# A change to a kernel

A Trainium2 kernel in raw Bass. Each change is traced through the code before it is run; then its result is given, and at the end why.

## The inputs

From the reference program:

~~~python
D_MODEL = 1024
BATCH = 1
SEQ = 512
DEPTH = 2
MEM_LEN = 256
SB_HEADS = 8
SB_HEAD_DIM = 64
SB_WIDTH = SB_HEADS * SB_HEAD_DIM
SB_BLOCK = 128
GDN_HEADS = 4
GDN_HEAD_DIM = 128
GDN_WIDTH = GDN_HEADS * GDN_HEAD_DIM
GDN_CHUNK = 64
CONV_WIDTH = 4
MIX_WIDTH = SB_WIDTH + GDN_WIDTH
OFF_SB = 3 * SB_WIDTH
OFF_GQKV = OFF_SB + 3 * GDN_WIDTH
OFF_GZ = OFF_GQKV + GDN_WIDTH
OFF_GA = OFF_GZ + GDN_HEADS
N_IN = OFF_GA + GDN_HEADS
XATTN_HEADS = 4
XATTN_HEAD_DIM = D_MODEL // XATTN_HEADS
D_FF = 2816
RMS_EPS = 1e-6
L2_EPS = 1e-6
F32 = jnp.float32
HEAD_DIM = 64
D_MIX = D_MODEL
N_HEADS_FOX = D_MIX // (2 * HEAD_DIM)
N_HEADS_DIL = D_MIX // (2 * HEAD_DIM)
D_FOX = N_HEADS_FOX * HEAD_DIM
D_DIL = N_HEADS_DIL * HEAD_DIM
N_IN_2 = 4 * D_FOX + N_HEADS_FOX + 4 * D_DIL
PLE_DIM = 256
ROPE_THETA = 500000.0
ROPE_DIM = HEAD_DIM // 4
DILATED_PATTERNS = ((128, 1), (512, 4), (2048, 16))
BLOCK = 128
EPS = 1e-6
NEG = -1e30
FORGET_BIAS_INIT = 3.0
_drawn_inputs = setup_inputs
def setup_inputs(seed=0):
    out = dict(first_inputs(seed))
    for name, value in second_inputs(seed + 1).items():
        if name != "x":
            out[name + "_2"] = value
    return out
def setup_inputs(seed=0):
    import zlib
    import numpy as np
    out = dict(_drawn_inputs(seed))
    spreads = {}
    factors = {'ffn1_norm': 4.939,
     'sb_out_norm': 4.295,
     'gdn_out_norm': 6.884,
     'xattn_norm': 8.0,
     'mem_norm': 8.0,
     'ffn2_norm': 7.545,
     'final_norm': 3.119,
     'norm_g_2': 3.229,
     'b_f_2': 47.808,
     'qk_norm_g_2': 5.925,
     'ple_norm_g_2': 12.395}
    for name, (base, spread) in spreads.items():
        noise = np.random.default_rng([zlib.crc32(name.encode()), seed]).standard_normal(out[name].shape)
        drawn = base * np.exp(spread * noise) if base else spread * noise
        out[name] = jnp.asarray(drawn.astype(out[name].dtype))
    for name, factor in factors.items():
        out[name] = (out[name] * factor).astype(out[name].dtype)
    return out
~~~

## The kernel

This version passes the check below. Parts that the changes do not touch are left out, as marked.

~~~python
import numpy as np
import concourse.bass as bass
from concourse import mybir
F32 = mybir.dt.float32
F32R = mybir.dt.float32r
I32 = mybir.dt.int32
ALU = mybir.AluOpType
ACT = mybir.ActivationFunctionType
AX = mybir.AxisListType
P = 128
D = 1024
S = 512
M = 256
DEPTH = 2
# ... lines 15 to 28 left out
HALF = P // 2
# ... lines 30 to 121 left out
class Kernel:
    RAWS, HIGHS, BANKS = 3, 2, 4
    PARTS = (4, 2)
    def __init__(self, nc, slabs):
        self.nc, self.slabs = nc, slabs
# ... lines 127 to 155 left out
        self.hi_ready = nc.alloc_semaphore("slab_hi_ready")
        self.split_done = nc.alloc_semaphore("slab_split")
        self.slab_used = nc.alloc_semaphore("slab_used")
        self.half_done = nc.alloc_semaphore("half_done")
        self.bank_free = nc.alloc_semaphore("bank_free")
# ... lines 161 to 189 left out
    def clear(self):
        counting = [*self.loaded, self.hi_ready, self.split_done, self.slab_used, self.half_done,
# ... lines 192 to 221 left out
    def first_high(self, act, g, q):
# ... lines 223 to 225 left out
        self.nc.scalar.activation(self.wh[:, g, t], self.raw[:, g, t], ACT.Copy) \
            .then_inc(self.hi_ready if part is None else self.first_hi[0], 1)
    def first_low(self, dve, g, q):
        part, a, b = self.first_parts(g)[q]
        t = slice(a * 2 * P, b * 2 * P)
        dve.wait_ge(*((self.hi_ready, g + 1) if part is None else (self.first_hi[0], self.first_hi[1] + part + 1)))
# ... lines 232 to 247 left out
    def high(self, act, g):
        if g < len(self.order):
            w = self.order[g][1]
            act.wait_ge(self.loaded[g % self.RAWS], 16 * (g // self.RAWS + (g % self.RAWS > 0)))
            if g >= self.HIGHS:
                act.wait_ge(self.slab_used, g - self.HIGHS + 1)
            self.nc.scalar.activation(self.wh[:, g % self.HIGHS, 0:w], self.raw[:, g % self.RAWS, 0:w],
                                      ACT.Copy).then_inc(self.hi_ready, 1)
    def low(self, dve, g):
        if g < len(self.order):
            w = self.order[g][1]
            dve.wait_ge(self.hi_ready, g + 1)
            self.nc.vector.tensor_tensor(self.wl[:, g % self.RAWS, 0:w], self.raw[:, g % self.RAWS, 0:w],
                                         self.wh[:, g % self.HIGHS, 0:w].bitcast(F32), ALU.subtract) \
                .then_inc(self.split_done, 1)
# ... lines 263 to 275 left out
    def low_half(self, dve, g, half):
        w = self.order[g][1] // 2
        t = slice(half * w, (half + 1) * w)
        dve.wait_ge(self.hi_ready, g + 1)
# ... lines 280 to 297 left out
    def scalar(self, act):
        pass
    def vector(self, dve):
        pass
# ... lines 302 to 325 left out
class NextX:
# ... lines 327 to 334 left out
    def high(self, act, c):
        k = self.k
        k.nc.scalar.activation(self.x[0][:, c, :], k.h[:, c, :], ACT.Copy, scale=self.gain[:, c:c + 1]) \
            .then_inc(k.xh_ready, 1)
# ... lines 339 to 344 left out
    def scalar(self, act, c):
        if self.x is not None:
            self.high(act, c)
        self.square(act, c)
    def low(self, dve, c):
        k = self.k
        dve.wait_ge(k.xh_ready, self.x0 + c + 1)
        k.nc.vector.scalar_tensor_tensor(out=self.x[1][:, c, :], in0=k.h[:, c, :], scalar=self.gain[:, c:c + 1],
                                         in1=self.x[0][:, c, :].bitcast(F32), op0=ALU.mult, op1=ALU.subtract) \
            .then_inc(k.x_ready, 1)
# ... lines 355 to 361 left out
    def vector(self, dve, c):
        if self.x is not None:
            self.low(dve, c)
        self.add(dve, c)
class Norm:
# ... lines 367 to 380 left out
    def norm_scalar(self, act):
# ... lines 382 to 388 left out
        last = nc.scalar.activation(k.rstd[:], k.rstd[:], ACT.Exp, scale=-0.5)
        if self.columns:
            act.wait_ge(k.rstd_log, self.log0 + 2)
            last = nc.scalar.activation(k.rcol[:], k.rcol[:], ACT.Exp, scale=-0.5)
        last.then_inc(k.rstd_ready, 1)
# ... lines 394 to 400 left out
    def scalar(self, act, s):
        pass
    def vector(self, dve, s):
        pass
# ... lines 405 to 410 left out
    def vector(self, dve):
        self.k.nc.vector.tensor_tensor(self.k.fold[:], self.k.fin[:], self.gain, ALU.mult).then_inc(self.made.sem, 1)
        dve.wait_ge(*self.made.at(1))
    def scalar(self, act):
        act.wait_ge(*self.made.at(1))
# ... lines 416 to 421 left out
    def scalar(self, act, c):
        super().scalar(act, c)
        k = self.k
        if c >= 3:
            act.wait_ge(*self.added.at(c - 2))
        k.nc.scalar.activation(self.sum2[:] if c == 0 else self.sq2[:, c % 2, :], k.h[:, c, :], ACT.Square,
                               scale=k.fin[:, c:c + 1]).then_inc(self.squared.sem, 1)
    def vector(self, dve, c):
        super().vector(dve, c)
        if c >= 1:
            dve.wait_ge(*self.squared.at(c + 1))
            if c >= 2:
                dve.wait_ge(*self.added.at(c - 1))
            self.k.nc.vector.tensor_tensor(self.sum2[:], self.sum2[:], self.sq2[:, c % 2, :], ALU.add) \
                .then_inc(self.added.sem, 1)
class FoldedNorm(Side):
    FIRST = 8
    def __init__(self, k, x):
# ... lines 440 to 442 left out
        self.first, self.logs = k.sq[:, 0, :], k.sq[:, 1, :]
# ... lines 444 to 456 left out
    def norm_scalar(self, act):
# ... lines 458 to 465 left out
        nc.scalar.activation(self.first, self.logs, ACT.Exp, scale=-0.5).then_inc(self.scaled.sem, 1)
# ... lines 467 to 481 left out
    def vector(self, dve, s):
        k, c = self.k, s - self.FIRST
        if c == 0:
            dve.wait_ge(*self.scaled.at(5))
        if 0 <= c < KC:
            k.nc.vector.scalar_tensor_tensor(out=k.h[:, c, :], in0=k.h[:, c, :], scalar=k.fin[:, c:c + 1],
                                             in1=self.first, op0=ALU.mult, op1=ALU.mult)
class Run:
    def __init__(self, slabs, at, width, moving, evac, kind="pair", extra=None, before=None):
        self.slabs, self.at, self.width, self.moving, self.evac = slabs, at, width, moving, evac
        self.kind, self.extra, self.before = kind, extra, before
# ... lines 493 to 495 left out
class Project(Stage):
    def __init__(self, k, runs, x=None, norm=None, sides=(), first=False):
        self.k, self.x, self.norm, self.sides, self.first = k, x, norm, list(sides), first
        self.split_later = False
        for side in self.sides:
            side.of = self
        self.slabs = [(r, i) for r in runs for i in range(r.slabs)]
        self.g0 = k.claim("slab", len(self.slabs))
        self.jobs = []
        for s, (r, i) in enumerate(self.slabs):
            k.order.append((r.at + i - i % 2, r.width, i % 2) if r.kind == "wide" else (r.at + i, r.width))
            ends = (k.slab_used, self.g0 + s + 1)
            if r.kind == "deep":
                made = [ends] if i % 2 else []
            elif r.kind == "wide":
                made = [*((k.half_done, k.claim("half") + 1) for n in range(r.moving[2] // P - 1)), ends] if i % 2 else []
            elif r.kind == "tokens" and r.moving[2] == M:
# ... lines 513 to 519 left out
        for jobs in self.jobs[s:]:
# ... lines 521 to 530 left out
            side.gpsimd(pool)
    def scalar(self, act):
        for s, (r, i) in enumerate(self.slabs):
            for side in self.sides:
                side.scalar(act, s)
            if s == 0 and self.norm is not None:
# ... lines 537 to 546 stand in the diff
            for side in self.sides:
                side.vector(dve, s)
            for n, job in enumerate(self.jobs[s]):
                if s == 0 and n == 0 and self.norm is not None:
                    self.norm.norm_vector(dve)
                dve.wait_ge(job.sem, job.value)
# ... lines 553 to 562 stand in the diff
            for side in self.sides:
                side.tensor(pe, s)
            early = self.first and s < len(k.PARTS)
            if not early:
                pe.wait_ge(k.split_done, self.g0 + s + 1)
            if r.before is not None:
                r.before(pe, i)
            for job in self.jobs[s] if r.kind != "wide" else ():
# ... lines 571 to 573 left out
            if r.kind == "pair":
                self.pair(pe, r, s, fresh, early)
            elif r.kind == "tokens":
                self.tokens(pe, r, s)
            elif r.kind == "wide":
                self.wide(pe, r, s, i)
            elif r.kind == "deep":
                self.deep(pe, r, s, i)
            else:
                self.gate(pe, r, s, fresh, i)
            if s == 0 and self.norm is not None and not self.first:
                self.norm.norm_tensor(pe)
    def pair(self, pe, r, s, fresh, early):
# ... lines 587 to 591 left out
        if fresh:
            for i in range(KC):
# ... lines 594 to 596 left out
                first, last = product(0, i), product(1, i)
        else:
            for i in range(KC):
                if early:
                    k.first_ready(pe, s, i)
                first = product(0, i)
            if early:
                self.norm.norm_tensor(pe)
            for i in range(KC):
                last = product(1, i)
        first.then_inc(k.half_done, 1)
        last.then_inc(k.slab_used, 1)
# ... lines 609 to 624 left out
        jobs, second = self.jobs[s + 1 - i % 2], i % 2
# ... lines 626 to 637 left out
    def deep(self, pe, r, s, i):
# ... lines 639 to 649 left out
    def gate(self, pe, r, s, fresh, i):
# ... lines 651 to 653 left out
        jobs = self.jobs[s]
        def plain(out, t):
# ... lines 656 to 664 left out
        if r.evac.last(i):
            gate(k.ps[:, jobs[0].bank, :]).then_inc(jobs[0].sem, 1)
            for half, (out, t) in enumerate(r.evac.halves(k, jobs)):
                mm = plain(out, t)
# ... lines 669 to 671 left out
        else:
            plain(k.ps[:, jobs[0].bank, :], slice(0, S)).then_inc(jobs[0].sem, 1)
# ... lines 674 to 677 left out
    def scalar(self, k, act, jobs, n, i):
        pass
# ... lines 680 to 684 left out
    def scalar(self, k, act, jobs, n, i):
        if self.then is not None:
            act.wait_ge(k.bank_free, jobs[n].n + 1)
            a = self.dest[:, 2 * i + n, 0:self.cols]
            k.nc.scalar.activation(a, a, self.then)
    def vector(self, k, dve, jobs, n, i):
        to, of = self.dest[:, 2 * i + n, 0:self.cols], k.ps[:, jobs[n].bank, 0:self.cols]
        if self.scale is None:
            ins = k.nc.vector.tensor_tensor(to, of, self.rows[:], ALU.mult)
        else:
            ins = k.nc.vector.scalar_tensor_tensor(out=to, in0=of, scalar=self.scale, in1=self.rows[:],
                                                   op0=ALU.mult, op1=ALU.mult)
        ins.then_inc(k.bank_free, 1)
# ... lines 698 to 700 left out
    def vector(self, k, dve, jobs, n, i):
        of = k.ps[:, jobs[n].bank, :].rearrange("p (t c) -> p t c", c=2 * P)
        to = self.dest[:, 2 * n:2 * n + 2, i * 2 * P:(i + 1) * 2 * P]
        r = self.columns[:, 2 * n:2 * n + 2].unsqueeze(2).broadcast_to([P, 2, 2 * P])
        ins = k.nc.vector.tensor_tensor(to, of, r, ALU.mult)
        ins.then_inc(k.bank_free, 1)
# ... lines 707 to 709 left out
    def vector(self, k, dve, jobs, n, i):
        to = self.dest[:, n, i // 2 * S:(i // 2 + 1) * S]
        k.nc.vector.tensor_scalar(to, k.ps[:, jobs[n].bank, :], self.columns[:, n:n + 1], None, ALU.mult) \
            .then_inc(k.bank_free, 1)
class AddOut(Evacuation):
    def __init__(self, scale, next_x):
        self.scale, self.next_x = scale, next_x
    def chunk(self, jobs, n, i):
        return 2 * i + n if len(jobs) == 2 else i // 2
    def vector(self, k, dve, jobs, n, i):
        h = k.h[:, self.chunk(jobs, n, i), :]
        k.nc.vector.scalar_tensor_tensor(out=h, in0=k.ps[:, jobs[n].bank, :], scalar=self.scale, in1=h,
                                         op0=ALU.mult, op1=ALU.add).then_inc(k.bank_free, 1)
    def scalar(self, k, act, jobs, n, i):
        act.wait_ge(k.bank_free, jobs[n].n + 1)
        self.next_x.scalar(act, self.chunk(jobs, n, i))
    def finish(self, k, dve, jobs, n, i):
        self.next_x.vector(dve, self.chunk(jobs, n, i))
# ... lines 728 to 733 left out
    def vector(self, k, dve, jobs, n, i):
        to = (self.silu, self.hid)[n][:, i % 2, :]
        k.nc.vector.tensor_tensor(to, k.ps[:, jobs[n].bank, :], k.rstd[:], ALU.mult).then_inc(k.bank_free, 1)
    def scalar(self, k, act, jobs, n, i):
        if n == 0:
            act.wait_ge(k.bank_free, jobs[0].n + 1)
            a = self.silu[:, i % 2, :]
            k.nc.scalar.activation(a, a, ACT.Silu).then_inc(k.act_done, 1)
        else:
            act.wait_ge(k.hid_ready, self.n0 + i + 1)
            k.nc.scalar.activation(self.hh[:, i, :], self.hid[:, i % 2, :], ACT.Copy).then_inc(k.hh_ready, 1)
# ... lines 745 to 754 left out
class GateOut(Evacuation):
    SPARE = 4
    def __init__(self, next_x, gate, product):
        self.next_x, self.gate, self.product = next_x, gate, product
    def claim(self, k):
        self.a0, self.g0 = k.claim("act", KC), k.claim("gated", KC)
        if self.next_x is None:
            self.half_ready = k.claim("half") + 1
            self.mixed0 = k.claim("gated", 2)
    def last(self, i):
        return self.next_x is None and i == KC - 1
# ... lines 766 to 768 left out
    def vector(self, k, dve, jobs, n, i):
        if n == (0 if self.last(i) else 1):
            k.nc.vector.tensor_tensor(self.gate[:, i % 2, :], k.ps[:, jobs[n].bank, :], k.rstd[:], ALU.mult) \
                .then_inc(k.gated, 1)
            if self.last(i):
                dve.wait_ge(k.act_done, self.a0 + i + 1)
                dve.wait_ge(k.half_done, self.half_ready)
                self.mix_half(k, dve, jobs, i, 0)
# ... lines 777 to 782 left out
    def scalar(self, k, act, jobs, n, i):
        if n != (0 if self.last(i) else 1):
            return
        act.wait_ge(k.gated, self.g0 + i + 1)
        a = self.gate[:, i % 2, :]
        k.nc.scalar.activation(a, a, ACT.Sigmoid).then_inc(k.act_done, 1)
        if self.next_x is not None:
            act.wait_ge(k.bank_free, jobs[1].n + 1)
            self.next_x.scalar(act, i)
    def finish(self, k, dve, jobs, n, i):
        if n == 0:
            return
        if self.last(i):
            self.mix_half(k, dve, jobs, i, 1)
            return
        h, a = k.h[:, i, :], self.product[:, i % 2, :]
        dve.wait_ge(k.act_done, self.a0 + i + 1)
        k.nc.vector.tensor_tensor(a, self.gate[:, i % 2, :], k.ps[:, jobs[0].bank, :], ALU.mult) \
            .then_inc(k.bank_free, 1)
        dve.wait_ge(k.bank_free, jobs[0].n + 1)
        k.nc.vector.tensor_tensor(h, h, a, ALU.add).then_inc(k.bank_free, 1)
# ... lines 804 to 810 stand in the diff
    def sync(self, sp):
        k, (xT, fin, con, par1, par2) = self.k, self.sources
        rows = xT.rearrange("(c p) s -> c p s", p=P)
        k.first_load(sp, 0)
        sp.dma_start(k.par1[:, 0, :], par1[0]).then_inc(k.params_in, 16)
# ... lines 816 to 830 left out
    def scalar(self, act):
        k = self.k
        for q in range(k.PARTS[0]):
            k.first_high(act, 0, q)
            if q == 0:
                act.wait_ge(k.params_in, 16)
            for c in self.chunks(q):
                act.wait_ge(self.x_in[c], 16 if c % len(self.chunks(q)) else 32)
                self.x.high(act, c)
        for q in range(k.PARTS[1]):
            k.first_high(act, 1, q)
        for c in range(KC):
            self.x.square(act, c)
        k.high(act, 2)
    def vector(self, dve):
        k = self.k
        k.nc.vector.memset(k.ones[:], 1.0).then_inc(k.ones_set, 1)
        for q in range(k.PARTS[0]):
            k.first_low(dve, 0, q)
            if q == 0:
                dve.wait_ge(k.params_in, 16)
            for c in self.chunks(q):
                self.x.low(dve, c)
        for q in range(k.PARTS[1]):
            k.first_low(dve, 1, q)
        for c in range(KC):
            self.x.add(dve, c)
        k.low(dve, 2)
    def tensor(self, pe):
        k = self.k
        pe.wait_ge(k.ones_set, 1)
        for n in range(self.WARM):
# ... lines 863 to 868 left out
    def scalar(self, act):
        act.wait_ge(self.k.const_in, self.landed)
    def vector(self, dve):
        dve.wait_ge(self.k.const_in, self.landed)
    def tensor(self, pe):
        pe.wait_ge(self.k.const_in, self.landed)
class Store(Stage):
    def __init__(self, k, out, gated):
        self.k, self.out, self.jobs, self.last = k, out, [jobs[1] for jobs in gated.jobs], gated.jobs[-1]
    def sync(self, sp):
# ... lines 879 to 882 left out
        for half in range(2):
            t = slice(half * S // 2, (half + 1) * S // 2)
            sp.wait_ge(k.bank_free, self.last[half].n + 1)
# ... lines 886 to 893 left out
class HeadNorm(Side):
    PAIRS, BUFFERS = 4, 3
    def __init__(self, k, jobs, sq, tables, at):
        self.k, self.jobs, self.sq, self.tables = k, jobs, sq, tables
# ... lines 898 to 903 left out
        self.hi_ready, self.lo_ready = Signal(k, "sb_soft_hi", 8), Signal(k, "sb_soft_lo", 8)
# ... lines 905 to 923 left out
    def low(self, p):
        return self.sq_lo[p % self.BUFFERS][:]
    def turns(self, p):
        return sum(1 for q in range(p + 1) if self.jobs[q // self.PAIRS][3] is not None)
    def scalar(self, act, s):
# ... lines 929 to 934 left out
        for p, a, job, is_q in self.due(s, 1):
# ... lines 936 to 942 left out
            nc.scalar.activation(self.sq_hi[:], self.buf(p), ACT.Copy).then_inc(self.hi_ready.sem, 1)
# ... lines 944 to 950 left out
    def tensor(self, pe, s):
        nc, ps = self.k.nc, self.k.ps
        for p, a, job, is_q in self.due(s, 2):
# ... lines 954 to 956 left out
            for c in range(2):
                nc.tensor.matmul(ps[:, 4 + c, :], self.tables.heads[:], self.sq_hi[:, c, :], start=True, stop=False)
                mm = nc.tensor.matmul(ps[:, 4 + c, :], self.tables.heads[:], self.low(p)[:, c, :],
# ... lines 960 to 984 left out
    def vector(self, dve, s):
        nc, ps = self.k.nc, self.k.ps
        self.by_sine(dve, s)
        self.by_cosine(dve, s)
        for p, t, a, job in self.turned(s, 3):
            dve.wait_ge(*self.turn_hi_ready.at(t))
            nc.vector.tensor_tensor(self.turn_lo[:], a, self.turn_hi[:].bitcast(F32), ALU.subtract) \
              .then_inc(self.turn_lo_ready.sem, 1)
        for p, a, job, is_q in self.due(s, 1):
            dve.wait_ge(*self.hi_ready.at(p + 1))
            nc.vector.tensor_tensor(self.low(p), self.buf(p), self.sq_hi[:].bitcast(F32), ALU.subtract) \
              .then_inc(self.lo_ready.sem, 1)
        for p, a, job, is_q in self.due(s, 2):
            dve.wait_ge(*self.rstd_ready.at(p + 1))
            ins = nc.vector.scalar_tensor_tensor(out=a, in0=a, scalar=job[2][0 if is_q else 1],
                                                 in1=self.buf(p), op0=ALU.mult, op1=ALU.mult)
            ins.then_inc(self.normed.sem, 1)
            if job[3] is None:
                dve.wait_ge(*self.normed.at(p + 1))
                dve.sem_inc(self.done.sem, 1)
# ... lines 1005 to 1021 left out
    def vector(self, dve, s):
        nc = self.k.nc
        if s == 0:
            dve.wait_ge(*self.zeroed.at(1))
            nc.vector.tensor_tensor(self.scaled[:, :, 0:8], self.w, self.gain[:, 0:KC].unsqueeze(2).broadcast_to([P, KC, 8]),
                                    ALU.mult).then_inc(self.weights_ready.sem, 1)
        elif s == 2:
            dve.wait_ge(*self.ready.at(1))
            nc.vector.tensor_tensor(self.rows[:], self.k.ps[:, 6, :], self.k.rstd[:], ALU.mult) \
              .then_inc(self.rows_ready.sem, 1)
        elif s == 4:
            dve.wait_ge(*self.turned_ready.at(1))
            nc.vector.tensor_copy(self.out[:], self.turned).then_inc(self.copied.sem, 1)
# ... lines 1035 to 1050 left out
class ForgetGates(Side):
# ... lines 1052 to 1061 left out
    def scalar(self, act, s):
        nc, e = self.k.nc, self.e
        if s == 5:
            act.wait_ge(*self.prepared.at(1))
            nc.scalar.activation(e[:], e[:], ACT.Exp).then_inc(self.logs.sem, 1)
            act.wait_ge(*self.logs.at(1))
            nc.scalar.activation(e[:], e[:], ACT.Ln, bias=1.0).then_inc(self.logs.sem, 1)
    def vector(self, dve, s):
# ... lines 1070 to 1085 left out
        elif s == 7:
# ... lines 1087 to 1091 left out
            for at in (32, 96):
                low = slice(at, at + 32)
                chain(nc.vector.tensor_tensor(to[low], sums[low], to[low].bitcast(F32), ALU.subtract))
# ... lines 1095 to 1103 left out
class SplitInput(Side):
    def __init__(self, k, src, hi, lo, buf, after):
        self.k, self.src, self.hi, self.lo, self.buf, self.after = k, src, hi, lo, buf, after
        self.landed = Signal(k, "splitinput_landed", 16)
        self.hi_ready = Signal(k, "splitinput_hi_ready", 1)
# ... lines 1109 to 1111 left out
    def scalar(self, act, s):
        if s == 1:
            act.wait_ge(*self.landed.at(16))
            self.k.nc.scalar.activation(self.hi[:], self.buf[:], ACT.Copy).then_inc(self.hi_ready.sem, 1)
    def vector(self, dve, s):
        if s == 1:
            dve.wait_ge(*self.hi_ready.at(1))
            self.k.nc.vector.tensor_tensor(self.lo[:], self.buf[:], self.hi[:].bitcast(F32), ALU.subtract)
Z_COLS = 1280
KEY_AT = ({0: 0, 1: 512, 3: 896, 2: 1024}, {2: 1280, 0: 1536, 1: 2048, 3: 2432})
ITEMS = (("o", 0), ("q", 0), ("q", 1), ("q", 2), ("q", 3), ("o", 1), ("k", 0), ("k", 1), ("k", 2), ("k", 3),
# ... lines 1123 to 1148 left out
class Mixer(Stage):
    PAIRS = SB_HEADS // 2
    BATCH = ((), (0,), (1, 2, 3, 4, 5), (6, 7, 8, 9, 10))
    def __init__(self, k, l, x, qk, v, raw, z, ab, tokens, memT, gain, kt):
# ... lines 1153 to 1157 left out
        self.g0 = k.claim("slab", 2 + SB_HEADS) + 1
# ... lines 1159 to 1170 left out
        self.ident, self.after = (k.at(f"sb_{n}", [P, P], k.sumsq_at + at, F32R) for n, at in (("identity", 0), ("after", 512)))
# ... lines 1172 to 1201 left out
        self.hi_ready, self.lo_ready = signal("mixed_hi", 4), signal("mixed_lo", 4)
# ... lines 1203 to 1228 left out
    def item(self, j):
        kind, n = ITEMS[j]
        data = self.o[:, n, :] if kind == "o" else self.raw[:, (0 if kind == "q" else 4) + n, :]
# ... lines 1232 to 1498 left out
    def tensor_invert(self, pe):
        last = len(self.levels)
# ... lines 1501 to 1505 left out
        for n in range(last):
# ... lines 1507 to 1509 left out
            if n + 1 < last:
# ... lines 1511 to 1514 left out
            if n + 1 < last:
# ... lines 1516 to 1536 left out
    def tensor_last_product(self, pe, g):
        last = len(self.levels)
        pe.wait_ge(*self.d_ready.at(TB + 2 * (last - 1) + g + 1))
# ... lines 1540 to 1593 left out
    def scalar(self, act):
# ... lines 1595 to 1608 left out
        def square(j):
            data, sq, bank = self.item(j)
            kind, n = ITEMS[j]
            if j >= 6:
                act.wait_ge(*self.normed.at(j - 5))
            if kind == "o":
                act.wait_ge(*self.o_copied.at(n + 1))
            else:
                act.wait_ge(*self.conv_silu.at((0 if kind == "q" else 4) + n + 1))
# ... lines 1618 to 1634 left out
        for p in range(self.PAIRS):
# ... lines 1636 to 1639 left out
            k.high(act, self.g0 + 2 * p + 1)
# ... lines 1641 to 1643 left out
            k.high(act, self.g0 + 2 * p + 2)
# ... lines 1645 to 1677 left out
        last = len(self.levels)
        for n in range(last):
            self.scalar_product(act, n, 1)
            if n + 1 < last:
# ... lines 1682 to 1684 left out
            if n == 0:
                k.high(act, self.g0 + SB_HEADS + 1)
# ... lines 1687 to 1703 left out
        k.high(act, self.g0 + SB_HEADS + 2)
# ... lines 1705 to 1718 left out
        to, col = (self.kend, g.kend) if part else (self.kbg, g.bg)
# ... lines 1720 to 1732 left out
    def vector(self, dve):
# ... lines 1734 to 1787 left out
        def norm(j):
            data, sq, bank = self.item(j)
            kind, n = ITEMS[j]
            dve.wait_ge(*self.rstd_ready.at(j + 1))
            if kind != "o":
# ... lines 1793 to 1805 left out
        for p in range(self.PAIRS):
# ... lines 1807 to 1821 left out
            k.low(dve, self.g0 + 2 * p + 1)
            evacuate(2 * p)
            k.low(dve, self.g0 + 2 * p + 2)
# ... lines 1825 to 1866 left out
        last = len(self.levels)
        for n in range(last):
            self.vector_change(dve, n, 1)
            if n + 1 < last:
# ... lines 1871 to 1912 left out
    def vector_lower(self, dve, c):
        nc, kk = self.k.nc, self.base(c)[2]
        lt, dec, low = self.of(self.lt, c), self.of(self.dec, c), slice(HALF, P)
# ... lines 1916 to 1920 left out
        nc.vector.tensor_tensor(lt[low, :, 0:HALF], self.bank(kk)[low, :, HALF:P], dec[low, :, HALF:P], ALU.mult) \
# ... lines 1922 to 1960 left out
    def vector_scan(self, dve):
# ... lines 1962 to 1995 left out
        self.k.low(dve, self.g0 + SB_HEADS + 2)
class GdnNorm(Side):
    def __init__(self, k, l, x, mixer):
# ... lines 1999 to 2004 left out
        self.squared, self.summed, self.logged, self.rstd_ready, self.normed, self.gated, self.hi_ready, self.lo_ready = (
            Signal(k, n, 4 + n.startswith("item")) for n in ("item_squared", "item_summed", "item_log", "item_rstd", "gn_y", "gn_gated",
                                      "gn_hi", "gn_lo"))
    def scalar(self, act, s):
# ... lines 2009 to 2031 left out
        elif s == 5:
            for c in range(4):
                act.wait_ge(*self.gated.at(c + 1))
                nc.scalar.activation(self.x[0][:, 4 + c, :], self.y[:, c, :], ACT.Copy).then_inc(self.hi_ready.sem, 1)
        elif s == 4:
            act.wait_ge(*self.mixer.normed.at(12))
            for c in range(4):
                nc.scalar.activation(self.x[0][:, c, :], self.mixer.o[:, c, :], ACT.Copy).then_inc(self.mixer.hi_ready.sem, 1)
# ... lines 2040 to 2050 left out
    def vector(self, dve, s):
# ... lines 2052 to 2067 left out
        elif s == 6:
            for c in range(4):
                dve.wait_ge(*self.hi_ready.at(c + 1))
                nc.vector.tensor_tensor(self.x[1][:, 4 + c, :], self.y[:, c, :], self.x[0][:, 4 + c, :].bitcast(F32),
                                        ALU.subtract).then_inc(self.lo_ready.sem, 1)
        elif s == 5:
            for c in range(4):
                dve.wait_ge(*self.mixer.hi_ready.at(c + 1))
# ... lines 2076 to 2094 left out
    def scalar(self, act, s):
        k, nc = self.k, self.k.nc
        if s == self.of.LAST + 2:
            act.wait_ge(*self.landed.at(16))
            nc.scalar.activation(self.squares[:], self.mem[:], ACT.Square).then_inc(self.squared.sem, 1)
        elif s == self.of.LAST + 4:
            act.wait_ge(*self.total.at(1))
            for n, (to, of) in enumerate(((k.mrow, k.ps[:, 6, 0:M]), (k.mcol, k.ps[:, 6, M:M + M // P]))):
                nc.scalar.activation(to[:], of, ACT.Ln, scale=1.0 / D, bias=EPS).then_inc(self.logged.sem, 1)
            for n, to in enumerate((k.mrow, k.mcol)):
                act.wait_ge(*self.logged.at(n + 1))
                nc.scalar.activation(to[:], to[:], ACT.Exp, scale=-0.5).then_inc(self.ready.sem, 1)
    def vector(self, dve, s):
        if s == self.of.LAST + 2:
            dve.wait_ge(*self.squared.at(1))
            self.k.nc.vector.tensor_reduce(self.sum[:], self.squares[:].rearrange("p c s -> p s c"), AX.X, ALU.add) \
                .then_inc(self.summed.sem, 1)
        elif s == self.of.LAST + 5:
            dve.wait_ge(*self.ready.at(2))
# ... lines 2114 to 2122 left out
class CrossAttend(Stage):
    TURNED = 6
    def __init__(self, k, slabs, x, queries, to, at, q, kt, v):
        self.k, self.x, self.queries, self.to, self.q, self.kt, self.v = k, x, queries, to, q, kt, v
        k.order += [(slabs + s, SLAB) for s in range(2)]
        self.q_in = k.counts["job"]
        self.g0 = k.claim("slab", 2)
        self.jobs = [[Job(k.claim("job"), k.half_done, k.claim("half") + 1),
                      Job(k.claim("job"), k.slab_used, self.g0 + s + 1)] for s in range(2)]
# ... lines 2132 to 2145 left out
        self.y_ready, self.hi_ready, self.lo_ready = (Signal(k, f"attend_{n}", 8) for n in ("y", "hi", "lo"))
# ... lines 2147 to 2228 left out
    def scalar(self, act):
# ... lines 2230 to 2252 left out
        def high(h):
            for c in (2 * h, 2 * h + 1):
                act.wait_ge(*self.y_ready.at(c + 1))
                nc.scalar.activation(self.to[0][:, c, :], k.sq[:, c % 2, :], ACT.Copy).then_inc(self.hi_ready.sem, 1)
# ... lines 2257 to 2259 left out
        k.high(act, self.g0 + 2)
# ... lines 2261 to 2264 left out
        high(0)
        copy_first(3)
        high(1)
        high(2)
        k.high(act, self.g0 + 3)
        high(3)
    def vector(self, dve):
# ... lines 2272 to 2308 left out
        def low(h):
            for c in (2 * h, 2 * h + 1):
                dve.wait_ge(*self.hi_ready.at(c + 1))
                nc.vector.tensor_tensor(self.to[1][:, c, :], k.sq[:, c % 2, :], self.to[0][:, c, :].bitcast(F32),
                                        ALU.subtract).then_inc(self.lo_ready.sem, 1)
# ... lines 2314 to 2317 left out
        k.low(dve, self.g0 + 2)
# ... lines 2319 to 2324 left out
        low(0)
        take(1)
        copy_rest(3)
        low(1)
        take(2)
        low(2)
        k.low(dve, self.g0 + 3)
        take(3)
        low(3)
class AttendPairs(Stage):
# ... lines 2335 to 2339 left out
    def __init__(self, k, before, heads, slab, gates, to, at, scores, bias, value, table, gate):
        self.k, self.to, self.scores, self.bias, self.value, self.table, self.gate = k, to, scores, bias, value, table, gate
        self.before, self.heads, self.gates, self.n, self.x = before, heads, gates, len(before.slabs), to
        before.split_later = True
# ... lines 2344 to 2347 left out
        self.g0 = k.claim("slab")
        self.jobs = [Job(k.claim("job"), k.half_done, k.claim("half") + 1),
                     Job(k.claim("job"), k.slab_used, self.g0 + 1)]
# ... lines 2351 to 2367 left out
        self.hi_ready = Signal(k, "attend_hi", 8)
# ... lines 2369 to 2469 left out
    def gpsimd(self, pool):
        for u in range(HEADS2 * self.UNITS):
# ... lines 2472 to 2476 left out
            if u % self.UNITS == 1 and 2 * self.UNITS <= u < (HEADS2 - 1) * self.UNITS:
                self.low(pool, u // self.UNITS - 2)
        for p in range(HEADS2 - 3, HEADS2):
            self.low(pool, p)
    def low(self, pool, p):
        xh, xl = self.to
        pool.wait_ge(*self.hi_ready.at(p + 1))
        self.k.nc.gpsimd.tensor_tensor(xl[:, p, :], self.k.sq[:, p % 2, :], xh[:, p, :].bitcast(F32), ALU.subtract) \
            .then_inc(self.lo_ready.sem, 1)
    def scalar(self, act):
# ... lines 2487 to 2504 left out
        def high(p):
            act.wait_ge(*self.y_ready.at(p + 1))
            nc.scalar.activation(xh[:, p, :], y[:, p % 2, :], ACT.Copy).then_inc(self.hi_ready.sem, 1)
# ... lines 2508 to 2511 left out
        k.high(act, self.g0 + 1)
        exp(2)
        self.gates.scalar(k, act, self.jobs, 0, 1)
        for u in range(units):
# ... lines 2516 to 2522 left out
            if u % self.UNITS == 1 and u >= self.UNITS:
                high(u // self.UNITS - 1)
        high(pairs - 1)
        k.high(act, self.g0 + 2)
    def vector(self, dve):
# ... lines 2528 to 2593 left out
        k.low(dve, self.g0 + 2)
# ... lines 2595 to 2636 left out
    def scalar(self, act, s):
        if s == 2:
            act.wait_ge(*self.angle.at(1))
            self.k.nc.scalar.activation(self.sin, self.ang[:], ACT.Sin).then_inc(self.sines.sem, 1)
            self.k.nc.scalar.activation(self.cos, self.ang[:], ACT.Sin, scale=0.5).then_inc(self.sines.sem, 1)
# ... lines 2642 to 2653 left out
            half = slice(at, at + 64)
            chain(nc.vector.tensor_tensor(self.pick[half], k.c("ident", at, HEADS2)[half],
                                          k.c("ident", at + 32, HEADS2)[half], ALU.add))
class Slab:
    def __init__(self, kind, j, g, jobs):
# ... lines 2659 to 2665 stand in the diff
        self.k, self.x, self.gain, self.next_x, self.first = k, x, gain, next_x, first
# ... lines 2667 to 2673 stand in the diff
        self.slabs = []
        self.g0 = k.claim("slab", 2 * (self.HALF + KC))
        for half in range(2):
            for j in range(half * self.HALF, (half + 1) * self.HALF):
                self.add("plain" if j < self.plain else "seven", j, at_in + j, SLAB)
            for c in range(KC):
                self.add("deep", (c, half), at_out + 2 * c + half, FSLAB)
        self.sevens = [s for s, a in enumerate(self.slabs) if a.kind == "seven"]
        n = len(self.sevens)
        self.n0, self.a0, self.p0 = k.claim("hidden", FC), k.claim("act", FC), k.claim("plain_hidden", self.plain)
# ... lines 2684 to 2695 left out
        self.free = {dt: a[:, self.plain:].rearrange("p j n s -> p (j n) s") for dt, a in self.hid.items()}
# ... lines 2697 to 2700 left out
    def add(self, kind, j, at, width):
        k, g = self.k, self.g0 + len(self.slabs)
        k.order.append((at, width))
        if kind == "plain":
            made = [(k.half_done, k.claim("half") + 1), (k.slab_used, g + 1)]
        else:
            made = [(k.slab_used, g + 1)] * (2 if kind == "seven" else 1)
        self.slabs.append(Slab(kind, j, g, [Job(k.claim("job"), *m) for m in made]))
    def rest_of(self, s):
        n = s - 2 - self.more_from
        return self.rest0 + n if 0 <= n and s < self.plain else None
    def seven(self, s):
        return s if s < len(self.slabs) and self.slabs[s].kind == "seven" else None
# ... lines 2714 to 2718 left out
    def group(self, s):
        j = self.slabs[s].j
        return 2 if j == self.plain else (j // self.HALF + j + 1) % 2
# ... lines 2722 to 2748 left out
        jobs = self.slabs[s].jobs
# ... lines 2750 to 2754 left out
    def more(self, s):
        return s or not self.first
# ... lines 2757 to 2763 left out
        for s, slab in enumerate(self.slabs):
# ... lines 2765 to 2768 left out
    def tensor(self, pe):
        k = self.k
        for s, slab in enumerate(self.slabs):
# ... lines 2772 to 2776 left out
            if slab.kind == "plain":
                self.tensor_plain(pe, s)
            elif slab.kind == "seven":
# ... lines 2780 to 2782 left out
    def tensor_plain(self, pe, s):
        k, slab = self.k, self.slabs[s]
        w, (xh, xl) = k.weights(slab.g), k.xa
        early = self.first and s < len(k.PARTS)
# ... lines 2787 to 2792 left out
        if s == 0:
            for i in range(KC):
                if early:
                    k.first_ready(pe, s, i)
                elif i == self.NORM_AT:
                    self.norm.norm_tensor(pe)
                self.x.input_ready(pe, i)
                first, last = product(0, i), product(1, i)
        else:
            for i in range(KC):
                if early:
                    k.first_ready(pe, s, i)
                first = product(0, i)
            if early:
                self.norm.norm_tensor(pe)
            for i in range(KC):
                last = product(1, i)
        first.then_inc(k.half_done, 1)
        last.then_inc(k.slab_used, 1)
# ... lines 2812 to 2839 left out
        k, slab = self.k, self.slabs[s]
# ... lines 2841 to 2849 left out
    def scalar(self, act):
        k = self.k
        for s, slab in enumerate(self.slabs):
# ... lines 2853 to 2855 left out
            if s == 0:
                self.norm.norm_scalar(act)
            if now is not None and slab.kind == "plain":
                self.scalar_enter(act, s)
                continue
            if slab.kind == "plain":
# ... lines 2862 to 2867 stand in the diff
                if self.rest_of(s + 2) is not None:
                    k.negate(act, slab.g + 2)
            else:
                self.scalar_ready(act, ahead)
                self.scalar_second(act, ahead)
            self.scalar_x(act, s, 0)
            if slab.kind != "deep":
                if slab.kind == "plain":
                    act.wait_ge(k.hid_ready, self.p0 + slab.j + 1)
# ... lines 2877 to 2885 stand in the diff
            if ahead is not None:
                self.scalar_first(act, ahead)
            if now is not None:
                self.scalar_keep(act, now)
            if ahead is not None:
                self.scalar_sums(act, ahead)
# ... lines 2892 to 2895 left out
        k, slab, now, ahead = self.k, self.slabs[s], s + 1, s + 2
# ... lines 2897 to 2913 left out
    def scalar_second(self, act, s):
        k = self.k
        k.nc.scalar.activation(self.highs(s, 2, 2), self.raw_half(k.raw, s, 1), ACT.Copy).then_inc(k.hi_ready, 1)
# ... lines 2917 to 2937 left out
        to = self.hidden(self.slabs[s].j, F32)[0][:, half * self.COLS:(half + 1) * self.COLS]
        k.nc.scalar.activation(to, third if half else gate, ACT.Silu).then_inc(k.act_done if half else k.bank_free, 1)
    def scalar_x(self, act, s, part):
        made = {(0, 0): ((self.A11, 1),), (0, 1): ((self.A12, 2), (self.S4, 2)),
                (1, 0): ((self.S3, 3), (self.S1, 4)), (1, 1): ((self.S2, 5), (self.A22, 6))}
        for u, n in made.get((s - self.x_from, part), ()):
            act.wait_ge(*self.x_made.at(n))
            self.k.nc.scalar.activation(self.bh[:, u], self.bx[:, u], ACT.Copy).then_inc(self.x_hi.sem, 1)
    def vector(self, dve):
        k, nc = self.k, self.k.nc
        for s, slab in enumerate(self.slabs):
# ... lines 2949 to 2953 left out
            if now is not None and slab.kind == "plain":
                self.vector_enter(dve, s)
                continue
            if s > self.x_from:
                self.vector_x(dve, s, 0)
            if slab.kind == "plain":
                for job, to in zip(slab.jobs, self.hidden(slab.j, F32)):
                    dve.wait_ge(job.sem, job.value)
                    nc.vector.tensor_tensor(to, k.ps[:, job.bank, :], k.rstd[:], ALU.mult).then_inc(k.bank_free, 1)
            elif slab.kind == "seven":
# ... lines 2964 to 2974 stand in the diff
            if slab.kind != "deep":
                (hh, hl), (silu, product) = self.hidden(slab.j), self.hidden(slab.j, F32)
                if slab.kind == "plain":
                    dve.wait_ge(k.act_done, self.a0 + slab.j + 1)
                    dve.wait_ge(k.bank_free, slab.jobs[1].n + 1)
                    nc.vector.tensor_tensor(product, silu, product, ALU.mult).then_inc(k.hid_ready, 1)
# ... lines 2981 to 2988 stand in the diff
                self.vector_first(dve, ahead)
                self.vector_rests(dve, ahead)
            if now is not None:
                self.vector_join(dve, now, 1)
            if ahead is not None:
                self.vector_second(dve, ahead)
    def vector_enter(self, dve, s):
        k, slab, now, ahead = self.k, self.slabs[s], s + 1, s + 2
        (hh, hl), (silu, product) = self.hidden(slab.j), self.hidden(slab.j, F32)
        for job, to in zip(slab.jobs, (silu, product)):
# ... lines 2999 to 3012 left out
        k, slab = self.k, self.slabs[s]
# ... lines 3014 to 3018 left out
        k, slab = self.k, self.slabs[s]
# ... lines 3020 to 3046 left out
    def vector_second(self, dve, s):
        k = self.k
        dve.wait_ge(k.hi_ready, self.slabs[s].g + 1)
# ... lines 3050 to 3058 left out
    def vector_x(self, dve, s, part):
        k, nc = self.k, self.k.nc
        b11, t1, t2, b21, t3, b22, t4 = (self.bx[:, u] for u in range(self.UNITS))
        at = s - self.x_from, part
# ... lines 3063 to 3080 left out
    def vector_row(self, half):
        k = self.k
        first, step = ((self.A11, 1), (self.A12, 2))[half]
        for n in range(self.BLOCK):
            c = half * self.BLOCK + n
            ins = k.nc.vector.scalar_tensor_tensor(
                out=self.bx[:, first:first + step + 1:step, n, :], in0=k.h[:, c, :].rearrange("p (t s) -> p t s", t=2),
                scalar=self.gain[:, c:c + 1], in1=k.rstd[:].rearrange("p (t s) -> p t s", t=2), op0=ALU.mult, op1=ALU.mult)
        ins.then_inc(self.x_made.sem, 1)
class FirstLayer:
# ... lines 3091 to 3109 left out
    def ffn(self, name, x, next_x, sides=(), first=False):
        return Ffn(self.k, (self.at(f"{name}_in"), self.at(f"{name}_out")), x, self.gain(f"{name}_norm"), next_x, sides, first)
# ... lines 3112 to 3132 left out
    def mix_out(self, next_x):
        return Project(self.k, [Run(4, self.at("mix_out"), SLAB, self.x(self.a), AddOut(1.0, next_x))],
# ... lines 3135 to 3143 left out
    def cross_out(self, next_x):
        return Project(self.k, [Run(4, self.at("xa_out"), SLAB, self.x(self.y), AddOut(1.0, next_x))], self.attended)
class SecondLayer:
# ... lines 3147 to 3181 left out
    def mix(self):
# ... lines 3183 to 3185 left out
        def scores(out, p, tb, c, first):
            qk, i = of(p, self.fox_qk, self.dil_qk)
            half = slice(64 * c, 64 * c + 64)
            return k.nc.tensor.matmul(out, qk[half, i, tb * P:(tb + 1) * P], qk[half, 4 + i, 0:(tb + 1) * P],
                                      start=first, stop=False, skip_group_check=True)
# ... lines 3191 to 3206 left out
    def project_out(self, next_x):
# ... lines 3208 to 3210 left out
        return Project(k, [Run(4, self.at("out"), SLAB, self.x(self.a), AddOut(1.0, next_x))], self.attended,
                       sides=[embedding])
    def gated(self, x, next_x):
        k = self.k
        evac = GateOut(next_x, k.scratch("sigmoid_gate", [P, 2, S], 49152), k.scratch("gated", [P, 2, S], 53248))
        return Project(k, [Run(KC, self.at("gate"), GSLAB, self.x(self.x2), evac, "gate",
                               extra=(self.ph, self.pl))], x, Norm(k, x))
def build(nc, xT, memT, slabs, par1_in, par2_in, fin, con, pT, pos, out):
# ... lines 3219 to 3223 left out
    first = [FirstLayer(k, l, memT) for l in range(DEPTH)]
# ... lines 3225 to 3227 left out
    for l, layer in enumerate(first):
# ... lines 3229 to 3234 left out
        x = NextX(k, k.xa, first[l + 1].gain("ffn1_norm")) if l + 1 < DEPTH else FoldedX(k, k.xa, 49152)
# ... lines 3236 to 3298 left out
    slabs = np.zeros((SLABS + 4, P, SLAB), np.float32)
# ... lines 3300 to 3308 left out
def kernel(**inputs):
# ... lines 3310 to 3313 left out
    args = [nc.dram_tensor(n, a.shape, mybir.dt.from_np(a.dtype), kind="ExternalInput").ap()
            for n, a in arrays.items()]
    out = nc.dram_tensor("out", (D, S), F32, kind="ExternalOutput").ap()
# ... lines 3317 to 3319 left out
~~~

## The check

Each version is built for the chip and then run in the instruction-level simulator with its race detector on. The run must end, and the outputs must be finite and agree with the reference within bounds. A version can fail by a data race, a semaphore race, a deadlock, NaN or inf, wrong values, a read of memory that it has not written, or a refusal by the build. The simulator fills memory that was never written with NaN and refuses most reads of bytes that still belong to an earlier tile.

## Change 1, to the kernel above

~~~diff
--- before.py
+++ after.py
@@ -537,10 +537,13 @@
                 self.norm.norm_scalar(act)
             if len(self.jobs[s]) == 2:
                 r.evac.scalar(self.k, act, self.jobs[s], 0, i)
-            if (s or not self.first) and not (self.split_later and s == len(self.slabs) - 1):
+            last, more = s == len(self.slabs) - 1, s or not self.first
+            if more and not last:
                 self.k.high(act, self.g0 + s + 2)
             if self.jobs[s]:
                 r.evac.scalar(self.k, act, self.jobs[s], len(self.jobs[s]) - 1, i)
+            if more and last and not self.split_later:
+                self.k.high(act, self.g0 + s + 2)
     def vector(self, dve):
         k = self.k
         for s, (r, i) in enumerate(self.slabs):
@@ -553,10 +556,13 @@
                 r.evac.vector(k, dve, self.jobs[s], n, i)
                 if n == 0 and len(self.jobs[s]) == 2:
                     r.evac.finish(k, dve, self.jobs[s], n, i)
-            if (s or not self.first) and not (self.split_later and s == len(self.slabs) - 1):
+            last, more = s == len(self.slabs) - 1, s or not self.first
+            if more and not last:
                 k.low(dve, self.g0 + s + 2)
             if self.jobs[s]:
                 r.evac.finish(k, dve, self.jobs[s], len(self.jobs[s]) - 1, i)
+            if more and last and not self.split_later:
+                k.low(dve, self.g0 + s + 2)
     def tensor(self, pe):
         k = self.k
         for s, (r, i) in enumerate(self.slabs):
@@ -804,7 +810,7 @@
         if self.next_x is not None:
             self.next_x.vector(dve, i)
 class LoadX(Stage):
-    WARM = 12
+    WARM = 20
     def __init__(self, k, x, sources):
         self.k, self.x, self.sources = k, x, sources
         self.x_in = k.x_in
@@ -2659,7 +2665,7 @@
         self.kind, self.j, self.g, self.jobs = kind, j, g, jobs
 class Ffn(Stage):
     HALF, BLOCK, COLS = FC // 2, KC // 2, S // 2
-    NORM_AT = 5
+    NORM_AT = 3
     UNITS, LAST = 7, FC + KC
     A11, S1, S2, A12, S3, S4, A22 = range(UNITS)
     def __init__(self, k, name_at, x, gain, next_x, sides=(), first=False):
@@ -2667,7 +2673,7 @@
         self.norm, self.sides = Norm(k, x), list(sides)
         for side in self.sides:
             side.of = self
-        self.plain, self.x_from = (5, 1) if first else (4, 0)
+        self.plain, self.x_from = (6, 1) if first else (4, 0)
         self.more_from = int(first)
         self.rest0 = k.claim("rest", self.plain - 2 - self.more_from)
         at_in, at_out = name_at
@@ -2862,6 +2868,9 @@
                 act.wait_ge(k.bank_free, slab.jobs[0].n + 1)
                 a = self.hidden(slab.j, F32)[0]
                 k.nc.scalar.activation(a, a, ACT.Silu).then_inc(k.act_done, 1)
+            if slab.kind == "deep" and slab.j[1]:
+                act.wait_ge(k.bank_free, slab.jobs[0].n + 1)
+                self.next_x.scalar(act, slab.j[0])
             if ahead is None:
                 if self.more(s):
                     k.high(act, slab.g + 2)
@@ -2877,9 +2886,6 @@
                 else:
                     act.wait_ge(k.bank_free, slab.jobs[1].n + 1)
                 k.nc.scalar.activation(self.hidden(slab.j)[0], self.hidden(slab.j, F32)[1], ACT.Copy).then_inc(k.hh_ready, 1)
-            elif slab.j[1]:
-                act.wait_ge(k.bank_free, slab.jobs[0].n + 1)
-                self.next_x.scalar(act, slab.j[0])
             self.scalar_x(act, s, 1)
             if now is not None:
                 self.scalar_seed(act, now)
@@ -2964,11 +2970,14 @@
                 self.vector_hidden(dve, s)
             else:
                 self.vector_add(dve, s)
+                if slab.j[1]:
+                    self.next_x.vector(dve, slab.j[0])
             if s <= self.x_from:
                 self.vector_x(dve, s, 0)
             if ahead is not None:
                 self.vector_sums(dve, ahead)
             elif self.rest_of(s + 2) is not None:
+                dve.wait_ge(k.hi_ready, slab.g + 3)
                 dve.sem_inc(k.split_done, 1)
             elif self.more(s):
                 k.low(dve, slab.g + 2)
@@ -2981,8 +2990,6 @@
                 self.vector_x(dve, s, 1)
                 dve.wait_ge(k.hh_ready, self.n0 + slab.j + 1)
                 nc.vector.tensor_tensor(hl, product, hh.bitcast(F32), ALU.subtract).then_inc(k.hl_ready, 1)
-            elif slab.j[1]:
-                self.next_x.vector(dve, slab.j[0])
             if now is not None:
                 self.vector_join(dve, now, 0)
             if ahead is not None:
~~~

### Trace

1. The hunks in order.
   - `Project.scalar`: for the last slab, `k.high(g0+s+2)` moves from before to after the closing `r.evac.scalar`. Touches `wh`, `hi_ready`.
   - `Project.vector`: likewise `k.low` moves after the closing `r.evac.finish`. Touches `wl`, `split_done`.
   - `LoadX.WARM` 12 to 20: eight more warm-up matmuls.
   - `Ffn.NORM_AT` 5 to 3: place of `norm_tensor` inside slab 0 on TensorE.
   - `plain` 5 to 6 for the first Ffn: slab 5 becomes plain; claims `rest`, `plain_hidden` and `half` and the view `free` follow.
   - `Ffn.scalar`: `next_x.scalar` for deep half-1 slabs moves before `k.high(slab.g+2)`.
   - `Ffn.vector`: `next_x.vector` moves directly behind `vector_add`, and a `wait_ge(k.hi_ready, slab.g+3)` precedes `sem_inc(k.split_done)`.

2. `Project`, condition. The old one was `(s or not first) and not (split_later and s == last)`. The new pair is `more and not last`, then `more and last and not split_later`. For s = 0 of several slabs, a middle slab, the last slab, and a one-slab stage, exactly the same calls occur. Every slab is still split once, so `hi_ready` and `split_done` keep their totals and order.

3. `Project`, can the later split hang? Take the last slab of `Run(4, ..., AddOut)`, s = 3. ScalarE: evac 0, evac 1, then `high(g0+5)`, which waits `slab_used >= g0+4`, the end of slab 3. VectorE: evac 0, finish 0, evac 1, finish 1, then `low(g0+5)`. Finish 1 runs `next_x.vector`, whose `low` waits `xh_ready`. That comes from ScalarE's `next_x.scalar`, which waits `bank_free >= jobs[1].n+1`, raised by VectorE's evac 1, already issued. Neither side waits on the moved split. TensorE needs slab g0+5 only as the second slab of the following stage; slab g0+4 was split at s = 2.

4. `Project` with `GateOut`: ScalarE waits `gated` (VectorE evac n = 1), runs Sigmoid, then waits `bank_free`, also raised by that evac in the `next_x` case or by the finish chain. Finish waits `act_done`, raised by the Sigmoid before any moved split. With `next_x` None the printed `last(i)` branch waits `half_done` from TensorE's last slab, which needs split_done from s-2. No cycle through the moved call.

5. Are `wh`/`raw` still safe with a later split? `high` waits its own `loaded` and `slab_used >= g-HIGHS+1`, and `low` waits `hi_ready >= g+1`. Both guards travel inside the functions, so a later call loses no wait. The following stage's own `high` calls come later on the same strict-FIFO queue, so slab order in `hi_ready` holds.

6. `WARM = 20`. The loop body is left out. The old count 12 already exceeded the eight PSUM banks, so a bare `n` as bank index cannot have been used. TensorE completes matmuls in program order, by the Trainium skill's TensorE page, so extra warm-ups precede the real products. The buffers of the warm-up cannot be read here.

7. `NORM_AT = 3`. In `tensor_plain`, s = 0 without `early`: i = 0, 1, 2 have run `input_ready` and products; at i = 3 `norm_tensor` runs before `input_ready(pe, 3)`. Could it wait for something that needs chunks 3 to 7 consumed? The sum of squares comes from `NextX.square` and `add` in the previous stage's evacuation, whose TensorE work is issued earlier. Neither `high` nor `low` of `NextX` shows a wait on this slab's products. The cost is a stall. Accumulation of the two products stays in the job banks; the bits concern one bank × quadrant, and the norm's bank is not in printed lines, but the interleaving existed at i = 5 already with both groups open.

8. `plain = 6`, indices. `rest0 = claim("rest", 6-2-1 = 3)`; `rest_of(s)` gives n = 0, 1, 2 for s = 3, 4, 5, equal to the claim. ScalarE at s = 1, 2, 3 calls `high` and `negate` for slabs 3, 4, 5; at s = 4 `ahead` is slab 6, the first seven; at s = 5 `now` is slab 6 and the entry path runs. Before, those events lay at s = 3 and 4. `x_from` = 1 puts ScalarE's x parts at s = 1 and 2, before s = 4.

9. `plain = 6`, counters. Slab 5 now makes `half_done` plus `slab_used` through `add("plain")`, and `tensor_plain` increments exactly both. `p0` claims six and `hid_ready` receives one per plain slab. Job count per input slab stays two, so bank numbers do not shift.

10. `plain = 6`, storage. Three rests in a row: slabs 3 and 5 share `wh[1]`-style slots (HIGHS = 2). `high` for slab 5 waits `slab_used` of slab 3, so its last reader is done. `wl` has three slots, so 3, 4, 5 differ. `free` shrinks from 5 to 4 hidden pairs, 10 to 8 tiles. Its carving is left out. `group`: j = 6 gives 2, j = 7 gives (0+8)%2 = 0, j = 8 gives 1; neighbours differ, as j = 4, 5, 6 give 2, 0, 1 in the layer with four plain.

11. The new wait. At s = 1, g = 1 it asks `hi_ready >= 4`, slab 3's high, matching `low`'s `g+1` for g = 3. ScalarE issues that `high` after Silu, which waits `bank_free` of job 0, given by VectorE before the wait. `high` then needs slab 1 finished, which VectorE has already waited for through its job. For a later layer, s = 0: `norm_scalar` precedes, fed by TensorE's `norm_tensor` within slab 0. No cycle, and ScalarE alone increments `hi_ready`. It only strengthens `split_done`.

12. Deep slabs, ScalarE. The moved code has its wait with it: `act.wait_ge(k.bank_free, slab.jobs[0].n + 1)`. For half 1 all sevens lie behind, so `ahead` is None. `high(slab.g+2)` follows, waiting this slab's `slab_used`, already met. Does writing `xa` earlier hit a reader? The wait stands behind the deep product of this slab, and in-order TensorE has then passed all plain and seven slabs.

13. Deep slabs, VectorE. `next_x.vector` waits `xh_ready`/`squared`, raised by ScalarE behind `bank_free` of this same `vector_add`; so `h[:, c]` is complete before the read, despite both being on VectorE. `FoldedX` at c = 3 waits `added.at(1)`, done at c = 1. Slab s+1's split came at s-1, so TensorE is not starved into a cycle. For half 0, `if slab.j[1]` is false, as before.

14. Weighing. No printed line gives a cycle, a lost wait or a mismatched count. The riskiest new access is slab 5's split into the `wh` slot of slab 3, closed by `act.wait_ge(self.slab_used, g - self.HIGHS + 1)`. The remaining doubt is the carving of `free` with 8 tiles, whose lines are left out. The forecast is a pass.

Verdict before the run: it passes the check (chance of passing: 77 in 100).

### Result

The version passed the check. It also gave the right result on a Trainium2 chip.

## Why change 1 passed

A near version failed with a semaphore race:

~~~text
SemaphoreRace: DVE (I-6588) increments semaphore 104:slab_split from 74 to 75 and is not ordered after PE (I-16003)'s wait for it >= 74, which can be met by DVE (I-6578) (incremented it to 74) and also by this update: on hardware the wait may pass after either.
~~~

From that version to this one:

~~~diff
--- before.py
+++ after.py
@@ -2978,4 +2978,5 @@
                 self.vector_sums(dve, ahead)
             elif self.rest_of(s + 2) is not None:
+                dve.wait_ge(k.hi_ready, slab.g + 3)
                 dve.sem_inc(k.split_done, 1)
             elif self.more(s):
~~~

The weak place is the bare `dve.sem_inc(k.split_done, 1)`. A semaphore increment is a sequencer instruction. The Trainium skill's PSUM page says the sequencer waits only for earlier instructions to be dispatched, not to complete. The increment can therefore overtake a `k.low` whose own increment fires on completion.

The near version's message shows this: DVE's update from 74 to 75 is unordered, so PE's wait for 74 could pass on the wrong one. Likely I-6578 is the `k.low` that now ends a `Project` and I-6588 the `sem_inc` at s = 0 of the following `Ffn`; the message does not name the lines. The move removed a protection. In the kernel before the change the closing `finish`, hence `next_x.vector`, followed that `k.low`. The next slab's products need those x results, so DVE's wait on their job implied the split was complete.

The added `dve.wait_ge(k.hi_ready, slab.g + 3)` restores the order. ScalarE's `k.high(act, slab.g + 2)` follows `act.wait_ge(k.bank_free, slab.jobs[0].n + 1)`, which this slab's DVE evacuation raises. VectorE is strict FIFO, so that evacuation completes after the earlier split.

The trace in hindsight. The forecast was right. The deciding risk was not reached: step 11 saw that the new wait "only strengthens `split_done`" without saying what it prevents, and steps 2 and 5 did not test what the moved `k.low` had ordered.

Step 4 is false in "also raised by that evac in the next_x case": `GateOut.vector` increments only `k.gated` for n = 1, and the printed `bank_free` increments are the two in `finish`. The no-cycle result stands, since `finish` waits on `act_done`, raised before ScalarE's `bank_free` wait.

Steps 6, 7 and 10 rested partly on left-out lines. The pass settles the doubts over the warm-up matmuls and the carving of `free` for this run.

To carry over. When a split that increments on completion is moved to the end of a stage, check every bare `sem_inc` on the same semaphore that follows: a wait or an explicit drain must order it after the earlier split's completion, or a wait must order it after the wait that counts that split, because the sequencer's increment does not wait for it.
